# A change to a kernel

A Trainium2 kernel in raw Bass. Each change is traced through the code before it is run; then its result is given, and at the end why.

## The inputs

From the reference program:

~~~python
D_MODEL = 1024
BATCH = 1
SEQ = 256
DEPTH = 1
D_RNN = 1024
RNN_BLOCKS = 8
RNN_BW = D_RNN // RNN_BLOCKS
CONV_W = 4
LRU_C = 8.0
N_HEADS = 8
HEAD_DIM = 128
D_ATTN = N_HEADS * HEAD_DIM
MOBA_BLOCK = 256
MOBA_TOPK = 3
Q_CHUNK = 32
N_BRANCH = 2
D_FF = 2816
FFN_CONV_W = 3
D_IN = 2 * D_RNN + 3 * D_ATTN + N_BRANCH * D_MODEL
EPS = 1e-6
NEG = -1e30
ROPE_THETA = 10000.0
BLOCK = 128
HEAD_DIM_2 = 64
SWA_HEADS = 8
SWA_KV_HEADS = 2
SWA_GROUP = SWA_HEADS // SWA_KV_HEADS
WINDOW = 128
MLA_HEADS = 8
MLA_NOPE_DIM = 64
MLA_ROPE_DIM = 32
MLA_V_DIM = 64
MLA_QK_DIM = MLA_NOPE_DIM + MLA_ROPE_DIM
Q_LORA_RANK = 384
KV_LORA_RANK = 256
D_FF_2 = -(-8 * D_MODEL // (3 * 256)) * 256
IN_SIZES = [
    SWA_HEADS * HEAD_DIM_2,
    SWA_KV_HEADS * HEAD_DIM_2,
    SWA_KV_HEADS * HEAD_DIM_2,
    Q_LORA_RANK,
    KV_LORA_RANK,
    MLA_ROPE_DIM,
    D_MODEL,
    D_MODEL,
]
IN_WIDTH = int(sum(IN_SIZES))
IN_OFFSETS = [int(v) for v in np.cumsum(IN_SIZES)[:-1]]
def setup_inputs(seed=0):
    out = dict(first_inputs(seed))
    for name, value in second_inputs(seed + 1).items():
        if name != "x":
            out[name + "_2"] = value
    return out
def setup_inputs(seed=0):
    import zlib
    import numpy as np
    out = dict(_drawn_inputs(seed))
    spreads = {}
    factors = {'norm1_g': 6.286,
     'conv_b': 3.466,
     'b_r': 8.0,
     'b_i': 8.0,
     'q_norm_g': 8.0,
     'k_norm_g': 8.0,
     'norm2_g': 3.353,
     'ffn_conv_b': 8.0,
     'mix_norm_g_2': 8.0,
     'swa_sinks_2': 165.083,
     'q_norm_g_2': 8.0,
     'kv_norm_g_2': 8.0,
     'ffn_norm_g_2': 13.455,
     'final_norm_g_2': 23.969}
    for name, (base, spread) in spreads.items():
        noise = np.random.default_rng([zlib.crc32(name.encode()), seed]).standard_normal(out[name].shape)
        drawn = base * np.exp(spread * noise) if base else spread * noise
        out[name] = __import__('jax').numpy.asarray(drawn.astype(out[name].dtype))
    for name, factor in factors.items():
        out[name] = (out[name] * factor).astype(out[name].dtype)
    return out
~~~

## The kernel

This version passes the check below. Parts that the changes do not touch are left out, as marked.

~~~python
import numpy as np
import concourse.bass as bass
from concourse import mybir
from contextlib import ExitStack
P = 128
SEQ = 256
HALVES = SEQ // P
D = 1024
KD = D // P
FF = 2816
FT = FF // P
HEADS = 8
SLAB = 2048
WIDE = SLAB // KD
RING = 3
EPS = 1e-6
NEG = -1e30
KW = 4
FKW = 3
D_IN2 = 3488
SEQ_COLS = 1440
QLAT, KVLAT = 384, 256
OFF_KA, OFF_VA, OFF_QL, OFF_KVL, OFF_KR = 512, 640, 768, 1152, 1408
MLA_D, NOPE, ROPE, VD = 96, 64, 32, 64
# ... lines 25 to 27 left out
G1, CONVW, CONVB, BR, BI, LAM, G2, MIXG, FFNG, QLG, KVLG, QG, KG, FCONV, _ = (
# ... lines 29 to 47 left out
PLAN, FFN1, FFN2 = slab_plan()
SLABS = len(PLAN)
STEPS = FF // WIDE
S_XR, S_G, S_RI, S_Q, S_K, S_V, S_GATE, S_PR, S_PA, S_OUT = 0, 4, 8, 9, 13, 17, 21, 29, 33, 37
S_RNN = S_Q + 1
S2_SEQ, S2_GA, S2_UQ, S2_UKV, S2_GB = FFN1 + 33, FFN1 + 39, FFN1 + 43, FFN1 + 45, FFN1 + 46
S2_OSWA, S2_OMLA, S2_OUT = FFN1 + 50, FFN1 + 52, FFN1 + 54
def strip_width(s):
    return SEQ_COLS - 4 * WIDE if S2_GA - 2 <= s < S2_GA else 2 * WIDE
def strip_of(s):
    if S_Q <= s < S_GATE:
        return (s - S_Q) // 2
    if S2_SEQ <= s < S2_GA:
        return (s - S2_SEQ) // 2
    return None
def group_plan():
    groups = []
    for s, (_, kind, _) in enumerate(PLAN):
# ... lines 66 to 74 left out
        elif s == S2_UKV:
            groups += [(s, i, ("dve", "act")[i % 2]) for i in range(4)]
        elif S2_OSWA <= s < S2_OUT:
            groups += [(s, i, "dve") for i in range(2)]
        else:
            groups.append((s, 0, "dve"))
# ... lines 81 to 86 stand in the diff
LAG_S, LAG_E, LAG_N, LAG_PT, LAG_PV = 1, 2, 3, 4, 5
def steps_at(s):
    if S_GATE <= s < S_PR + LAG_PV:
        return [s - S_GATE]
    if S2_GA <= s <= S2_OMLA:
        first = sum(STEPS_AT[:s - S2_GA])
        return [100 + first + i for i in range(STEPS_AT[s - S2_GA])]
# ... lines 94 to 99 left out
def gate_of(s):
    if S2_GA <= s < S2_UQ:
        return s - S2_GA
    if S2_GB <= s < S2_OSWA:
        return s - S2_GB + S2_UQ - S2_GA
    return None
# ... lines 106 to 111 left out
def program(nc, t):
    f32, f32r = mybir.dt.float32, mybir.dt.float32r
    ALU, ACT, AX = mybir.AluOpType, mybir.ActivationFunctionType, mybir.AxisListType.X
    with ExitStack() as ctx:
# ... lines 116 to 122 left out
        pairs = [(sb(f"ahi{i}", [P, KD, SEQ], f32r), sb(f"alo{i}", [P, KD, SEQ], f32r)) for i in range(3)]
        X = sb("x_res", [P, KD, SEQ])
        XA = sb("xa", [P, SLAB])
        GG = sb("gg", [P, SLAB])
        VV = sb("vv", [P, SLAB])
        T0 = sb("gate0", [P, KD, SEQ])
        T1 = sb("gate1", [P, KD, SEQ])
        QK = sb("qk", [P, 2 * SLAB])
# ... lines 131 to 135 left out
        pT = sb("pT", [P, 2, 3 * P])
        masks = sb("masks", [P, 2, 3 * P])
        ident = sb("ident", [P, P])
        ones = sb("ones", [P, P])
# ... lines 140 to 143 left out
        epst = sb("epst", [P, 1])
# ... lines 145 to 147 left out
        sinks = sb("sinks", [P, 2, HEADS])
        rowt = sb("rowt", [1, HEADS])
        root = sb("root", [P, SEQ])
        root2 = sb("root2", [P, 2])
        rstd_bc = sb("rstd_bc", [P, SEQ])
# ... lines 153 to 156 left out
        ss2 = sb("ss2", [P, 2, 2])
# ... lines 158 to 168 left out
        SQ = VV[:, :].rearrange("p (k n) -> p k n", k=KD)
# ... lines 170 to 179 left out
        def kv_parts(bank, h, c):
            src = bank[:, :].rearrange("p (n d) -> p n d", n=4)
            return ((kf[:, h, 4 * c:4 * c + 4, 0:NOPE], src[:, :, 0:NOPE]),
                    (vb[:, h, 4 * VD * c:4 * VD * c + 4 * VD].rearrange("p (n d) -> p n d", n=4), src[:, :, NOPE:P]))
        u2 = QK[:, 0:HALVES * SEQ_COLS].rearrange("p (h d) -> p h d", h=HALVES)
# ... lines 185 to 189 left out
        qbf = XA[:, 0:HALVES * HEADS * MLA_D].rearrange("p (h d) -> p h d", h=HALVES)
        kf = GG[:, 0:HALVES * HEADS * MLA_D].rearrange("p (h n d) -> p h n d", h=HALVES, n=HEADS)
# ... lines 192 to 194 left out
        actf = QK[:, 2048:2560].rearrange("p (m n) -> p m n", m=2)
        act_parts = [tuple(a[:, 2 * i:2 * i + 2, :] for a in pairs[1]) for i in range(2)]
        fing = T0[:, 0:4, :].rearrange("p k n -> p (k n)")
# ... lines 198 to 205 stand in the diff
        hi_ready, lo_ready, down_used = sem("hi_ready"), sem("lo_ready"), sem("down_used")
        group_done = sem("group_done")
        bank_free = {"act": sem("bank_free_act"), "dve": sem("bank_free_dve")}
# ... lines 209 to 213 left out
        h_hi, h_lo, sq_ready, ssum, rms_root, rstd_ready, rms_root2, rstd2_ready = (sem(n) for n in (
# ... lines 215 to 223 left out
        aT, aTe, aS, aM, aE, aN, aPT, aPTe, aPV, aH, aL = (sem(n) for n in (
# ... lines 225 to 227 left out
        rope_q, rope_ka, cq_ss, cq_r, cq_s, cq_T, cq_hi, cq_lo = (sem(n) for n in (
            "rope_q", "rope_ka", "cq_ss", "cq_r", "cq_scaled", "cq_T", "cq_hi", "cq_lo"))
        qb_ready, kv_ready, mla_ready, rope_k = sem("qb_ready"), sem("kv_ready"), sem("mla_ready"), sem("rope_k")
        sink_T, sink_ready = sem("sink_T"), sem("sink_ready")
# ... lines 232 to 260 left out
        def _(sp_eng):
# ... lines 262 to 265 left out
            def load(s):
# ... lines 267 to 277 left out
                if kind == "strip":
                    col, half = arg
                    width = strip_width(s)
                    view = r[:, 0:4 * width].rearrange("p (k n) -> p k n", k=4)
                    src = w.rearrange("(b k a p) n -> b a p k n", b=2, a=2, p=64)[half]
# ... lines 283 to 292 left out
                else:
                    k, width = {"rows4": (4, 512), "rows3": (3, QLAT), "rows2": (2, 1024)}[kind]
                    view = r[:, 0:k * width].rearrange("p (k n) -> p k n", k=k)
                    src = w.rearrange("(k a p) n -> a p k n", a=2, p=64)
                    halves(slot, lambda a: src[a][:, :, arg:arg + width], view)
            def load_cols(s, slot, name, j, free=True):
                if free:
                    e.wait_ge(lo_ready, s - RING + 1)
                src = t[name][0].rearrange("(k a p) n -> a p k n", a=2, p=64)
                view = raw[slot][:, :].rearrange("p (k n) -> p k n", k=KD)
                halves(slot, lambda a: src[a][:, :, bass.ts(j, WIDE)], view)
            def load_down(s, slot, name, j):
                e.wait_ge(lo_ready, s - RING + 1)
                src = t[name][0].rearrange("(j k a p) n -> a p j k n", k=2, a=2, p=64)
# ... lines 307 to 320 left out
            for i in range(2):
                e.dma_start(X[:, 4 * i:4 * i + 4, :], t["xT"][:, 4 * i:4 * i + 4, :]).then_inc(in_x[i], 16)
# ... lines 323 to 329 left out
            e.dma_start(rowt[:, :], t["swa_sinks_2"]).then_inc(in_misc, 16)
# ... lines 331 to 335 left out
            def gains():
                e.wait_ge(m_lo, 2 * (4 - POOL_MERGES))
                e.wait_ge(m_lo_pool, 2 * POOL_MERGES)
                e.dma_start(fing, t["final_norm_g"].rearrange("(a n) -> a n", a=1).to_broadcast([P, D])).then_inc(
# ... lines 340 to 345 left out
            e.wait_ge(out_done, 16 * 2 * HALVES)
        @block.scalar
        def _(e):
            count = [0]
            def link(ins):
                count[0] += 1
                ins.then_inc(act_step, 1)
                e.wait_ge(act_step, count[0])
            def hi(slot, raw_v, used):
# ... lines 355 to 357 left out
                e.activation(whi[slot][:, :], raw[slot][:, :], ACT.Copy).then_inc(hi_ready, 1)
            def pre(s):
                if s < SLABS:
                    hi(s % RING, raw_value(s), used_value(s - RING) if s >= RING else None)
            def free_bank(ins):
                ins.then_inc(bank_free["act"], 1)
            def norm_hi(n, gains, h_dst, chunks):
                for c in chunks:
                    e.wait_ge(*x_value(n, c))
                    e.activation(h_dst[:, c, :], X[:, c, :], ACT.Copy, scale=gains[:, c:c + 1]).then_inc(h_hi, 1)
            def squares(n, i):
                e.activation(SQ[:, 2 * i:2 * i + 2, :], X[:, 2 * i:2 * i + 2, :], ACT.Square).then_inc(sq_ready, 1)
# ... lines 370 to 377 stand in the diff
                if u is not None and not (8 <= u < 16 and u % 2):
                    n_t = t_count(u)
# ... lines 380 to 384 left out
                    if u < 8:
                        e.activation(qT[:, b, :], PST[:, 0:SEQ], ACT.Copy)
                        e.activation(kT[:, b, :], PST[:, SEQ:2 * SEQ], ACT.Copy, scale=qkg[:, :]).then_inc(aTe, 1)
                    else:
                        e.activation(qkT[0:d, b, :, :], PST[0:d, :].rearrange("p (i n) -> p i n", i=2),
                                     ACT.Copy).then_inc(aTe, 1)
                u = unit_of(step - LAG_PT) if step - LAG_PT >= kind_base else None
                if u is not None:
# ... lines 393 to 395 left out
                    e.activation(pT[:, u % 2, :], PSPT[u % 2][:, 0:3 * P], ACT.Copy).then_inc(aPTe, 1)
                u = unit_of(step - LAG_PV) if step - LAG_PV >= kind_base else None
# ... lines 398 to 404 stand in the diff
                    if u >= 3:
                        e.wait_ge(aPT, u - 2)
                    for h in range(HALVES):
                        cols = slice(0, P) if h == 0 else slice(P, 3 * P)
                        if u < 8:
                            scale = cq[:, 0, h, u:u + 1]
                        else:
                            scale = (64 ** -0.5) if u < 16 else MLA_D ** -0.5
                        ins = e.activation(pr[:, u % 3, cols], sm[:, u % 2, cols], ACT.Exp,
                                           bias=nb[:, u % 3, h:h + 1], scale=scale,
                                           accum_out=sums[:, u % 3, h:h + 1])
                    if 8 <= u < 16:
                        hd = swa_head(u)
                        ins = e.activation(esink[:, u % 3, :], nb[:, u % 3, :], ACT.Exp,
                                           bias=sinks[:, 0, hd:hd + 1])
# ... lines 420 to 422 left out
            e.activation(whi[0][:, 0:SLAB // 2], raw[0][:, 0:SLAB // 2], ACT.Copy).then_inc(first_hi, 1)
            e.activation(whi[0][:, SLAB // 2:], raw[0][:, SLAB // 2:], ACT.Copy).then_inc(hi_ready, 1)
# ... lines 425 to 430 left out
            e.activation(sp[:, 1, :], sp[:, 0, :], ACT.Exp, scale=-1.0).then_inc(sp_exp, 1)
            pre(2)
            def xa_parts(s):
                e.wait_ge(xa_ready, s + 1)
                e.activation(pairs[1][0][:, 2 * s:2 * s + 2, :], xa[:, 2 * s:2 * s + 2, :], ACT.Copy).then_inc(xa_hi, 1)
            for s in range(S_XR, S_G):
# ... lines 437 to 439 left out
                e.wait_ge(bank_free["dve"], s + 1)
                for m in range(2):
                    c = 2 * s + m
                    ins = e.activation(xa[:, c, :], xrp[:, s % 2, m, 0:SEQ], ACT.Identity,
                                       scale=pcol[:, CONVW + c:CONVW + c + 1], bias=pcol[:, CONVB + c:CONVB + c + 1])
# ... lines 445 to 447 left out
            for s in range(S_G, S_RI):
# ... lines 449 to 453 left out
                e.wait_ge(bank_free["dve"], s + 1)
                e.activation(gg[:, 2 * i:2 * i + 2, :], gg[:, 2 * i:2 * i + 2, :], ACT.Gelu_apprx_tanh).then_inc(g_ready, 1)
            for i in range(8):
                g = GROUP_OF[(S_RI, i)]
                e.wait_ge(group_done, g + 1)
# ... lines 459 to 465 stand in the diff
            e.wait_ge(sp_ready, 1)
            pre(S_RI + 2)
            pre(S_RI + 3)
            def decays(chunks):
                for m in chunks:
                    e.activation(decay[:, m, :], T0[:, m, :], ACT.Exp, scale=sp[:, 2, m:m + 1], bias=sp[:, 2, m:m + 1])
                    e.activation(T0[:, m, :], T0[:, m, :], ACT.Tanh, scale=sp[:, 7, m:m + 1],
                                 bias=sp[:, 7, m:m + 1]).then_inc(t_ready, 1)
            def evac_strip(s, dst, col):
                g = GROUP_OF[(s, 0)]
                width = strip_width(s)
                e.wait_ge(group_done, g + 1)
                for h, bank in enumerate(strip_banks(strip_of(s))):
                    free_bank(e.activation(dst[:, h, col:col + width], bank[:, 0:width], ACT.Copy,
                                           scale=rstd_sq[:, h:h + 1]))
                e.wait_ge(bank_free["act"], emptied(g)[1])
            def rnn_chunk(m):
                if m >= 2:
                    e.wait_ge(ya_ready, m - 1)
                e.activation(rnn_sq[:, m % 2, :], T0[:, m, :], ACT.Sqrt).then_inc(sqt_ready, 1)
            def head_squares(s, dst, col):
                if strip_of(s):
                    e.wait_ge(head_sums, strip_of(s))
# ... lines 489 to 493 left out
            for s in range(S_Q, S_GATE):
                pre(s + 3)
                which, i = divmod(s - S_Q, 4)
                dst = (q_s, k_s, v_s)[which]
# ... lines 498 to 503 left out
                if s == S_V:
                    e.wait_ge(head_sums, 4)
                    e.activation(rqk[:, :, :, :], ssqk[:, :, :, :], ACT.Sqrt, bias=epst[:, :],
                                 scale=1.0 / P).then_inc(qk_ss, 1)
# ... lines 508 to 513 left out
            e.wait_ge(bank_free["act"], emptied(GROUP_OF[(S_GATE - 1, 0)])[1])
            def gate_tile(i):
                return (T0 if i < 4 else T1)[:, 2 * (i % 4):2 * (i % 4) + 2, :]
            def merge_parts(first, n0):
                def run(i):
                    e.wait_ge(merged, n0 + i + 1)
                    e.activation(pairs[0][0][:, 2 * i:2 * i + 2, :], T0[:, 2 * i:2 * i + 2, :],
                                 ACT.Copy).then_inc(m_hi, 1)
# ... lines 522 to 524 left out
            for s in range(S_GATE, FFN1):
# ... lines 526 to 529 left out
                last = s in (S_OUT - 1, FFN1 - 1)
# ... lines 531 to 540 left out
                if s < S_PR:
                    i = s - S_GATE
                    e.wait_ge(bank_free["dve"], emptied(GROUP_OF[(s, 0)])[1])
                    e.activation(gate_tile(i), gate_tile(i), ACT.Tanh, scale=0.5).then_inc(gate_t, 1)
            def ffn(which, base, n0, func):
                g_up = GROUP_OF[(base, 0)]
                free0 = emptied(g_up)[1]
                def post(j, pre_a, pre_b, pre_c, last=False):
# ... lines 549 to 553 left out
                    else:
                        e.wait_ge(bank_free["dve"], j * 2 + (free0 + 1))
# ... lines 556 to 560 left out
                    if not last and not (isinstance(j, int) and j == 0):
                        e.wait_ge(down_used, j + n0 // STEPS * (STEPS - 1))
                    e.activation(act_parts[last][0], actf, ACT.Copy).then_inc(f_hi, 1)
# ... lines 564 to 573 left out
                last = base + 3 * (STEPS - 1) - 1
# ... lines 575 to 580 left out
            for s in range(S2_SEQ, S2_GA):
# ... lines 582 to 585 left out
                if (s - S2_SEQ) % 2:
                    evac_strip(s, u2, WIDE * (s - S2_SEQ - 1))
            e.wait_ge(bank_free["act"], U2_FREE[5])
            for h in range(HALVES):
                link(e.activation(junk[:, 0:QLAT], u2[:, h, OFF_QL:OFF_QL + QLAT], ACT.Square,
                                  accum_out=ss2[:, 0, h:h + 1]))
                link(e.activation(junk[:, 0:KVLAT], u2[:, h, OFF_KVL:OFF_KVL + KVLAT], ACT.Square,
# ... lines 593 to 605 stand in the diff
                for c in CQ_ROUND[r]:
                    e.activation(pairs[1][0][:, c, :], (PSA, PSPT[0], PSA)[r][:, SEQ * (c % 2):SEQ * (c % 2) + SEQ],
                                 ACT.Copy, scale=pcol[:, QLG + c:QLG + c + 1]).then_inc(cq_hi, 1)
            for s in range(S2_GA, FFN2):
# ... lines 610 to 619 left out
                if s == S2_GA + 2:
                    cq_parts(2)
                if S2_UQ <= s < S2_UKV:
                    for h in range(HALVES):
# ... lines 624 to 635 stand in the diff
                    pre(s + 2)
                last = s in (S2_OUT - 1, FFN2 - 1)
                if S2_OUT <= s < FFN2 - 1:
                    pre(s + 3)
                if S2_OMLA <= s < S2_OUT:
                    for i in range(2):
                        mp2(2 * (s - S2_OMLA) + i)
                if s >= S2_OUT:
                    i = s - S2_OUT
                    norm_hi(3, pcol[:, FFNG:FFNG + KD], pairs[2][0], (2 * i, 2 * i + 1))
# ... lines 646 to 654 stand in the diff
                e.wait_ge(down_bank, 4 + h + 1)
                for c in range(2):
                    ins = e.activation(VV[:, 0:512], ps[2 + 2 * h + c][:, :], ACT.Square,
                                       accum_out=fin[:, 2 * h + c:2 * h + c + 1])
                    link(ins)
                link(e.activation(fin2[:, h:h + 1], fin[:, 2 * h:2 * h + 1], ACT.Identity,
                                  bias=fin[:, 2 * h + 1:2 * h + 2]))
                e.activation(fin2[:, 2 + h:3 + h], fin2[:, h:h + 1], ACT.Sqrt, bias=epst[:, :],
                             scale=1.0 / D).then_inc(fin_root, 1)
        @block.vector
        def _(e):
            count = [0]
            def link(ins):
                count[0] += 1
                ins.then_inc(dve_step, 1)
                e.wait_ge(dve_step, count[0])
# ... lines 671 to 674 left out
            def pre(s):
                if s < SLABS:
                    lo(s, s % RING)
            def bc2(ap, n):
                return ap.unsqueeze(1).to_broadcast([P, n, SEQ])
# ... lines 680 to 685 left out
            def inv(n, seq):
                if seq:
                    e.wait_ge(rms_root2, n // 2 + 1)
                    e.reciprocal(rstd_sq[:, :], root2[:, :]).then_inc(rstd2_ready, 1)
                e.wait_ge(rms_root, n + 1)
                e.reciprocal(rstd_bc[:, :], root[:, :]).then_inc(rstd_ready, 1)
# ... lines 692 to 698 stand in the diff
                u, un, ul = (unit_of(step - lag) if step - lag >= kind_base else None
                             for lag in (LAG_S, LAG_N, LAG_PV))
                if un is not None:
                    e.wait_ge(aE, un + 1)
                    if 8 <= un < 16:
                        link(e.tensor_tensor(sums[:, un % 3, :], sums[:, un % 3, :], esink[:, un % 3, :], ALU.add))
# ... lines 705 to 708 left out
                if u is not None:
# ... lines 710 to 716 left out
                    if u < 8:
                        e.tensor_tensor(nb[:, u % 3, :], mx[:, u % 2, :], cq[:, 1, :, u], ALU.mult).then_inc(aM, 1)
                    elif u < 16:
                        hd = swa_head(u)
                        e.tensor_scalar(nb[:, u % 3, :], mx[:, u % 2, :], -(64 ** -0.5), sinks[:, 1, hd:hd + 1],
                                        ALU.mult, ALU.min).then_inc(aM, 1)
                    else:
                        e.tensor_scalar(nb[:, u % 3, :], mx[:, u % 2, :], -(MLA_D ** -0.5), None,
                                        ALU.mult).then_inc(aM, 1)
# ... lines 726 to 732 stand in the diff
                e.memset(xrp[:, b, :, 0:KW - 1], 0.0)
            e.memset(ones[:, :], 1.0).then_inc(consts, 1)
            e.wait_ge(in_par, 16)
# ... lines 736 to 792 left out
            def rnn_chunk(m):
                e.wait_ge(t_ready, m + 1)
                e.wait_ge(sqt_ready, m + 1)
                if m == 0:
                    e.wait_ge(g_ready, 4)
                if m >= 2:
                    e.wait_ge(ya_lo, m - 1)
                h, root_a, ya = rnn_t[:, 0, :], rnn_t[:, 1, :], rnn_t[:, 2 + m % 2, :]
                a, z = decay[:, m, :], T1[:, m, :]
                e.scalar_tensor_tensor(z, z, 1.0, xa[:, m, :], ALU.add, ALU.mult)
                link(e.scalar_tensor_tensor(root_a, a, 1.0, rnn_sq[:, m % 2, :], ALU.add, ALU.mult))
                link(e.tensor_tensor(z, z, root_a, ALU.mult))
# ... lines 805 to 819 stand in the diff
                    e.tensor_scalar(cq[:, 1], ssqk[:, 0], -(P ** -0.5), None, ALU.mult)
                    for h in range(HALVES):
                        kk = k_s[:, h, :].rearrange("p (n d) -> p n d", n=HEADS)
                        ins = e.tensor_tensor(kk, kk, ssqk[:, 1, h, :].unsqueeze(2).to_broadcast([P, HEADS, P]),
# ... lines 824 to 826 left out
                return (T0 if i < 4 else T1)[:, 2 * (i % 4):2 * (i % 4) + 2, :]
            def gate(s, i):
                normed(GROUP_OF[(s, 0)], gate_tile(i))
# ... lines 830 to 836 stand in the diff
                pass
            def merge(i, n0, cut):
# ... lines 839 to 841 left out
                if i >= POOL_MERGES:
                    e.wait_ge(m_hi, n0 + i + 1)
                    e.tensor_tensor(pairs[0][1][:, tiles, :], T0[:, tiles, :], pairs[0][0][:, tiles, :].bitcast(f32),
                                    ALU.subtract).then_inc(m_lo, 1)
# ... lines 846 to 856 stand in the diff
                if early_att(s):
                    pre(s + 2)
                last = s in (S_OUT - 1, FFN1 - 1)
                cut = nothing if last or early_att(s + 1) else lambda: pre(s + 3)
                if s < S_PR:
                    gate(s, s - S_GATE)
# ... lines 863 to 880 left out
            def ffn(which, base, n0, n):
# ... lines 882 to 892 left out
                def post(j, pre_a, pre_b, pre_c, last=False):
# ... lines 894 to 898 left out
                    dst = upn[:, :, FKW - 1:] if which == 1 else cv
                    e.tensor_tensor(dst, bank_u[:, :].rearrange("p (m n) -> p m n", m=2), bc2(rstd_bc[:, :], 2),
                                    ALU.mult).then_inc(bank_free["dve"], 1)
                    e.wait_ge(bank_free["dve"], j * 2 + free0)
# ... lines 903 to 920 left out
                    e.tensor_tensor(gt, bank_g[:, :].rearrange("p (m n) -> p m n", m=2), bc2(rstd_bc[:, :], 2),
                                    ALU.mult).then_inc(bank_free["dve"], 1)
                    e.wait_ge(bank_free["dve"], j * 2 + (free0 + 1))
# ... lines 924 to 928 left out
                    e.tensor_tensor(act_parts[last][1], actf, act_parts[last][0].bitcast(f32), ALU.subtract).then_inc(f_lo, 1)
# ... lines 930 to 939 left out
                last = base + 3 * (STEPS - 1) - 1
                post(STEPS - 1, lambda: pre(last + 3), lambda: pre(last + 4), lambda: None, True)
            ffn(1, FFN1, 0, 1)
            for b in range(4):
                e.wait_ge(down_bank, b + 1)
                e.tensor_tensor(X[:, 2 * b:2 * b + 2, :], ps[2 + b][:, :].rearrange("p (m n) -> p m n", m=2),
                                X[:, 2 * b:2 * b + 2, :], ALU.add).then_inc(x_ready, 1)
# ... lines 947 to 951 left out
            def rope_queries(a):
                if a == 0:
                    e.wait_ge(in_misc, 16 * 7)
                    e.wait_ge(bank_free["act"], U2_FREE[1])
                src = u2[:, :, 256 * a:256 * a + 256].rearrange("p h (n d) -> p h n d", n=4)
                dst = q_r[:, :, :].rearrange("p h (n b d) -> p h b n d", b=2, d=64)[:, :, a]
# ... lines 958 to 967 left out
                e.tensor_tensor(dst[:, :, :, 32:64], t2, t3, ALU.add).then_inc(rope_q, 1)
            for s in range(S2_SEQ, S2_GA):
                pre(s + 3)
                if s == S2_SEQ + 1:
                    inv(2, True)
                if S2_SEQ + 2 <= s < S2_SEQ + 4:
# ... lines 974 to 979 stand in the diff
                    e.scalar_tensor_tensor(pairs[1][1][:, c, :],
                                           (PSA, PSPT[0], PSA)[r][:, SEQ * (c % 2):SEQ * (c % 2) + SEQ],
                                           pcol[:, QLG + c:QLG + c + 1],
                                           pairs[1][0][:, c, :].bitcast(f32), ALU.mult,
                                           ALU.subtract).then_inc(cq_lo, 1)
# ... lines 985 to 991 stand in the diff
                steps = steps_at(s)
                if s == S2_UKV:
# ... lines 994 to 1042 left out
        def _(e):
            def fold(n):
                for i in range(1, 4):
# ... lines 1046 to 1048 left out
                    e.tensor_tensor(SQ[:, 0:2, :], SQ[:, 0:2, :], SQ[:, 2 * i:2 * i + 2, :], ALU.add).then_inc(folded, 1)
                e.wait_ge(folded, 3 * n + 3)
                e.tensor_tensor(SQ[:, 0, :], SQ[:, 0, :], SQ[:, 1, :], ALU.add).then_inc(sq_fold, 1)
            fold(0)
            for s in range(S_XR, S_G):
                e.wait_ge(xa_hi, s + 1)
                e.tensor_tensor(pairs[1][1][:, 2 * s:2 * s + 2, :], xa[:, 2 * s:2 * s + 2, :],
                                pairs[1][0][:, 2 * s:2 * s + 2, :].bitcast(f32), ALU.subtract).then_inc(xa_lo, 1)
            e.wait_ge(group_done, GROUP_OF[(S_RI, 7)] + 1)
            for m in range(KD):
                ya = rnn_t[:, 2 + m % 2, :]
                e.wait_ge(ya_ready, m + 1)
                e.tensor_copy(pairs[1][0][:, m, :], ya).then_inc(ya_hi, 1)
# ... lines 1062 to 1074 left out
            def link(ins):
                steps[0] += 1
                ins.then_inc(pool_step, 1)
                e.wait_ge(pool_step, steps[0])
# ... lines 1079 to 1095 left out
            e.wait_ge(bank_free["act"], U2_FREE[3])
            for h in range(HALVES):
                src = u2[:, h, OFF_KA:OFF_KA + P].rearrange("p (n d) -> p n d", n=2)
                dst = k_r[:, h, :].rearrange("p (n d) -> p n d", n=2)
                rotate(src[:, :, 0:32], src[:, :, 32:64], dst[:, :, 0:32], dst[:, :, 32:64],
                       ropeA[:, 0, h, :], ropeA[:, 1, h, :], 2, 32, rope_ka if h else None)
            e.wait_ge(bank_free["act"], U2_FREE[5])
            for h in range(HALVES):
                src = u2[:, h, OFF_KR:OFF_KR + ROPE].unsqueeze(1)
                dst = krr[:, h, :].unsqueeze(1)
# ... lines 1106 to 1110 left out
            for i in range(2):
                for h in range(HALVES):
                    e.wait_ge(bank_free["act"], emptied(GROUP_OF[(S2_UQ + i, h)])[1])
                    src = qb[:, h, 4 * i:4 * i + 4]
# ... lines 1115 to 1119 left out
        def _(e):
            def three(out, lhs, rhs, first, last):
                e.matmul(out, lhs[0], rhs[0], start=first, stop=False, skip_group_check=True)
# ... lines 1123 to 1135 stand in the diff
                pass
            def feature_tiles(out, slot, kk, width, act, tiles, k0=0, ready=always):
                for k in range(kk):
                    ready(k)
                    for n, (c, o) in enumerate(tiles):
                        ins = three(out[:, o:o + SEQ], weights(slot, k, slice(c, c + P), width),
# ... lines 1142 to 1151 left out
            def strips(s, act, ready):
                strip, half = strip_of(s), PLAN[s][2][1]
                width = strip_width(s)
                if half == 0 and strip >= 2:
                    e.wait_ge(bank_free["act"], emptied(GROUP_OF[(s - 3, 0)])[1])
                for k in range(4):
                    ready(4 * half + k)
                    for h, out in enumerate(strip_banks(strip)):
                        ins = three(out[:, 0:width], tuple(a[:, 4 * half + k, P * h:P * h + P] for a in act),
                                    weights(s % RING, k, slice(0, width), width), k == 0 and half == 0,
                                    k == 3 and half == 1)
                ins.then_inc(group_done, 1)
            def sums(n, seq):
                e.wait_ge(sq_fold, n + 1)
# ... lines 1166 to 1174 stand in the diff
                if u is not None and not (8 <= u < 16 and u % 2):
                    n_t = t_count(u)
                    if n_t >= 2:
# ... lines 1178 to 1184 stand in the diff
                        e.wait_ge(bank_free["act"], emptied(GROUP_OF[(S2_GA - 1, 0)])[1])
                    if u == 16:
                        e.wait_ge(mla_ready, 1)
                        e.wait_ge(rope_k, 1)
                        for i in (2, 3):
                            who, n = emptied(GROUP_OF[(S2_UKV, i)])
                            e.wait_ge(bank_free[who], n)
                    for h in range(HALVES):
                        for i in range(2):
                            if u < 8:
                                src = (q_s, k_s)[i][:, h, P * u:P * u + P]
                            elif u < 16:
                                c = (u - 8) // 2
                                src = q_r[:, h, P * c:P * c + P] if i == 0 else k_r[:, h, :]
                            else:
                                src = (qb, kf)[i][:, h, u - 16, :]
# ... lines 1201 to 1204 left out
                if u is not None:
                    e.wait_ge(aTe, t_count(u))
                    if u >= 2:
                        e.wait_ge(aM, u - 1)
# ... lines 1209 to 1214 stand in the diff
                u = unit_of(step - LAG_PT) if step - LAG_PT >= kind_base else None
                if u is not None:
                    e.wait_ge(aN, u + 1)
# ... lines 1218 to 1221 left out
                    for i in range(3):
                        ins = e.transpose(PSPT[u % 2][:, P * i:P * i + P], pr[:, u % 3, P * i:P * i + P], ident[:, :])
                    ins.then_inc(aPT, 1)
# ... lines 1225 to 1232 stand in the diff
                        v = [u2[:, h, OFF_VA:OFF_VA + P] for h in range(2)]
# ... lines 1234 to 1242 stand in the diff
                if i < POOL_MERGES:
                    e.wait_ge(m_lo_pool, POOL_MERGES * block + i + 1)
                else:
                    e.wait_ge(m_lo, (4 - POOL_MERGES) * block + i - POOL_MERGES + 1)
            def slab(s, act, layout="feature", ready=always, hook=None):
# ... lines 1248 to 1253 left out
                if kind == "strip":
                    strips(s, act, lambda k: (hook() if hook and k % 4 == 2 else None, ready(k)))
                    return
                n = sum(1 for x in GROUPS if x[0] == s)
# ... lines 1258 to 1267 stand in the diff
                        if hook and (i, k) == (0, 4):
                            hook()
                        if s == 0 and k == KD // 2:
# ... lines 1271 to 1291 left out
            for s in range(S_XR, FFN1):
                if s == S_RI:
                    e.wait_ge(xa_lo, 4)
# ... lines 1295 to 1301 stand in the diff
                    S_PA: lambda k: e.wait_ge(aL, k + 1),
                    S_OUT: lambda k: merge_ready(0, k),
                }.get(s, always)
                act = pairs[1] if s == S_RI or S_PR <= s < S_PA else pairs[2] if S_PA <= s < S_OUT else pairs[0]
                slab(s, act, "position" if S_Q <= s < S_GATE else "feature", ready)
                if s == S_XR:
                    sums(0, True)
            def ffn(which, base, n, n0):
# ... lines 1310 to 1324 left out
                def down(j, s, slot, first=False, last=False):
# ... lines 1326 to 1346 left out
                    ins.then_inc(down_bank if last else down_used, 1)
# ... lines 1348 to 1355 left out
                def step(j, first=False):
                    s = j * 3 + (base - 1)
                    for i in range(2):
                        wide(j, s + i, (base + 2 + i) % RING, i,
                             lambda: e.wait_ge(bank_free["dve"], (j - 1) * 2 + (free0 + i)))
# ... lines 1361 to 1364 left out
                last = base + 3 * STEPS - 1
                down(STEPS - 1, last, last % RING, last=True)
            ffn(1, FFN1, 1, 0)
            def cq_transposes(r):
                e.wait_ge(cq_s, 1)
# ... lines 1370 to 1377 left out
            for s in range(S2_SEQ, FFN2):
                ready = {
# ... lines 1380 to 1382 left out
                    S2_OSWA: lambda k: e.wait_ge(aL, 8 + 2 * k + 2),
# ... lines 1384 to 1415 left out
    before = np.where(k > q, 0.0, NEG)
# ... lines 1417 to 1440 left out
~~~

## The check

Each version is built for the chip and then run in the instruction-level simulator with its race detector on. The run must end, and the outputs must be finite and agree with the reference within bounds. A version can fail by a data race, a semaphore race, a deadlock, NaN or inf, wrong values, a read of memory that it has not written, or a refusal by the build. The simulator fills memory that was never written with NaN and refuses most reads of bytes that still belong to an earlier tile.

## Change 1, to the kernel above

~~~diff
--- before.py
+++ after.py
@@ -81,6 +81,22 @@
     return groups
 GROUPS = group_plan()
 GROUP_OF = {(s, i): g for g, (s, i, _) in enumerate(GROUPS)}
+def bank_plan():
+    banks, last, before = [], {}, []
+    for g, (s, i, _) in enumerate(GROUPS):
+        if strip_of(s) is not None:
+            b = None
+        elif s == S_RI:
+            b = i % 4
+        elif s in (S2_OSWA + 1, S2_OMLA + 1):
+            b = 2 + i
+        else:
+            b = g % 2
+        before.append(last.get(b))
+        banks.append(b)
+        last[b] = g
+    return banks, before
+BANK, BEFORE = bank_plan()
 def emptied(g):
     who = GROUPS[g][2]
     return who, sum(1 for x in GROUPS[:g + 1] if x[2] == who)
@@ -198,8 +214,12 @@
         outp = GG[:, :].rearrange("p (h d) -> p h d", h=HALVES)
         ps = [ctx.enter_context(nc.psum_tensor(f"ps{i}", [P, 512], f32)) for i in range(8)]
         def strip_banks(strip):
-            return (ps[2], ps[3]) if strip % 2 == 0 else (ps[4], ps[5])
+            return (ps[6], ps[7]) if strip % 2 == 0 else (ps[4], ps[5])
         PST, PSS, PSPT, PSPV, PSA, PSB = ps[2], (ps[3], ps[7]), (ps[4], ps[6]), ps[5], ps[6], ps[7]
+        def pv_half(u):
+            return PSPV[:, SEQ * (u % 2):SEQ * (u % 2) + SEQ]
+        def sums_banks(n):
+            return (ps[2], ps[3]) if n == 2 else (PSA, PSB)
         in_x = [sem("in_x0"), sem("in_x1")]
         in_par, in_misc, in_fing, out_done = sem("in_par"), sem("in_misc"), sem("in_fing"), sem("out_done")
         raw_in = [sem(f"raw_in{i}") for i in range(RING)]
@@ -370,8 +390,8 @@
             def roots(n, seq):
                 e.wait_ge(ssum, n + 1)
                 if seq:
-                    e.activation(root2[:, :], PSB[:, 0:2], ACT.Sqrt, bias=epst[:, :], scale=1.0 / D).then_inc(rms_root2, 1)
-                e.activation(root[:, :], PSA[:, 0:SEQ], ACT.Sqrt, bias=epst[:, :], scale=1.0 / D).then_inc(rms_root, 1)
+                    e.activation(root2[:, :], sums_banks(n)[1][:, 0:2], ACT.Sqrt, bias=epst[:, :], scale=1.0 / D).then_inc(rms_root2, 1)
+                e.activation(root[:, :], sums_banks(n)[0][:, 0:SEQ], ACT.Sqrt, bias=epst[:, :], scale=1.0 / D).then_inc(rms_root, 1)
             def att(step):
                 kind_base = 0 if step < 100 else 100
                 u = unit_of(step)
@@ -398,7 +418,7 @@
                 if u is not None:
                     e.wait_ge(aPV, u + 1)
                     rows, chunk = yb_place(u)
-                    e.activation(pairs[2][0][rows, chunk, :], PSPV[rows, 0:SEQ], ACT.Copy).then_inc(aH, 1)
+                    e.activation(pairs[2][0][rows, chunk, :], pv_half(u)[rows, :], ACT.Copy).then_inc(aH, 1)
                 u = unit_of(step - LAG_E) if step - LAG_E >= kind_base else None
                 if u is not None:
                     e.wait_ge(aM, u + 1)
@@ -459,7 +479,7 @@
                 for m in range(2):
                     blk = 2 * (i % 4) + m
                     dst = (T0 if i < 4 else T1)[:, blk, :]
-                    ins = e.activation(dst, ps[g % 2][:, SEQ * m:SEQ * m + SEQ], ACT.Tanh, scale=0.5,
+                    ins = e.activation(dst, ps[BANK[g]][:, SEQ * m:SEQ * m + SEQ], ACT.Tanh, scale=0.5,
                                        bias=halfb[:, 8 * (i // 4) + blk:8 * (i // 4) + blk + 1])
                 free_bank(ins)
             e.wait_ge(bank_free["act"], 8)
@@ -593,13 +613,6 @@
                                   accum_out=ss2[:, 1, h:h + 1]))
             e.activation(r2[:, 0, :], ss2[:, 0, :], ACT.Sqrt, bias=epst[:, :], scale=1.0 / QLAT)
             e.activation(r2[:, 1, :], ss2[:, 1, :], ACT.Sqrt, bias=epst[:, :], scale=1.0 / KVLAT).then_inc(cq_ss, 1)
-            e.wait_ge(cq_r, 1)
-            for h in range(HALVES):
-                e.activation(u2[:, h, OFF_QL:OFF_QL + QLAT], u2[:, h, OFF_QL:OFF_QL + QLAT], ACT.Copy,
-                             scale=ss2[:, 0, h:h + 1])
-                ins = e.activation(u2[:, h, OFF_KVL:OFF_KVL + KVLAT], u2[:, h, OFF_KVL:OFF_KVL + KVLAT], ACT.Copy,
-                                   scale=ss2[:, 1, h:h + 1])
-            ins.then_inc(cq_s, 1)
             mp2 = merge_parts(S2_OMLA, 4)
             def cq_parts(r):
                 e.wait_ge(cq_T, r + 1)
@@ -624,12 +637,12 @@
                         g = GROUP_OF[(s, h)]
                         e.wait_ge(group_done, g + 1)
                         i = s - S2_UQ
-                        free_bank(e.activation(qbf[:, h, QLAT * i:QLAT * i + QLAT], ps[g % 2][:, 0:QLAT], ACT.Copy))
+                        free_bank(e.activation(qbf[:, h, QLAT * i:QLAT * i + QLAT], ps[BANK[g]][:, 0:QLAT], ACT.Copy))
                 if s == S2_UKV:
                     for i in (1, 3):
                         g = GROUP_OF[(s, i)]
                         e.wait_ge(group_done, g + 1)
-                        for dst, src in kv_parts(ps[g % 2], i // 2, 1):
+                        for dst, src in kv_parts(ps[BANK[g]], i // 2, 1):
                             ins = e.activation(dst, src, ACT.Copy)
                         free_bank(ins)
                 if S2_UQ <= s <= S2_UKV:
@@ -646,9 +659,9 @@
                     squares(3, i)
                 if last:
                     pre(s + 3)
-                if gate_of(s) is not None:
-                    i = gate_of(s)
-                    e.wait_ge(bank_free["dve"], emptied(GROUP_OF[(s, 0)])[1])
+                if gate_of(s - 1) is not None:
+                    i = gate_of(s - 1)
+                    e.wait_ge(bank_free["dve"], emptied(GROUP_OF[(s - 1, 0)])[1])
                     e.activation(gate_tile(i), gate_tile(i), ACT.Tanh, scale=0.5).then_inc(gate_t, 1)
             ffn(2, FFN2, STEPS, ACT.Silu)
             for h in range(HALVES):
@@ -692,7 +705,7 @@
                 e.wait_ge(rstd_ready, n + 1)
             def normed(g, dst):
                 e.wait_ge(group_done, g + 1)
-                e.tensor_tensor(dst, ps[g % 2][:, :].rearrange("p (m n) -> p m n", m=2), bc2(rstd_bc[:, :], 2),
+                e.tensor_tensor(dst, ps[BANK[g]][:, :].rearrange("p (m n) -> p m n", m=2), bc2(rstd_bc[:, :], 2),
                                 ALU.mult).then_inc(bank_free["dve"], 1)
             def att(step):
                 kind_base = 0 if step < 100 else 100
@@ -726,7 +739,7 @@
                 if ul is not None:
                     e.wait_ge(aH, ul + 1)
                     rows, chunk = yb_place(ul)
-                    e.tensor_tensor(pairs[2][1][rows, chunk, :], PSPV[rows, 0:SEQ],
+                    e.tensor_tensor(pairs[2][1][rows, chunk, :], pv_half(ul)[rows, :],
                                     pairs[2][0][rows, chunk, :].bitcast(f32), ALU.subtract).then_inc(aL, 1)
             e.memset(epst[:, :], EPS)
             for b in range(2):
@@ -805,15 +818,22 @@
                 link(e.tensor_tensor_scan(h, a, z, 0.0, ALU.mult, ALU.add))
                 e.scalar_tensor_tensor(ya, h, 0.5, gg[:, m, :], ALU.mult, ALU.mult).then_inc(ya_ready, 1)
             for s in range(S_Q, S_GATE):
-                pre(s + 3)
-                if 0 <= s - S_RNN < KD:
-                    rnn_chunk(s - S_RNN)
+                if s != S_V:
+                    pre(s + 3)
+                    if 0 <= s - S_RNN < KD:
+                        rnn_chunk(s - S_RNN)
                 if s <= S_V and s > S_Q and (s - S_Q) % 2 == 0:
                     strip = strip_of(s - 1)
                     e.wait_ge(head_sq, strip + 1)
                     e.reduce_sum(ssqk[:, strip // 2, :, 4 * (strip % 2):4 * (strip % 2) + 4],
                                  sq_heads[:, :, :].rearrange("p h (n d) -> p h n d", n=4), AX).then_inc(head_sums, 1)
+                if s == S_V:
+                    pre(s + 3)
+                    rnn_chunk(s - S_RNN)
                 if s == S_V + 1:
+                    e.wait_ge(sink_T, 1)
+                    link(e.tensor_copy(sinks[:, 0, :], PST[:, 8:8 + HEADS]))
+                    e.tensor_scalar(sinks[:, 1, :], sinks[:, 0, :], -1.0, None, ALU.mult).then_inc(sink_ready, 1)
                     e.wait_ge(qk_ss, 1)
                     link(e.reciprocal(ssqk[:, :, :, :], rqk[:, :, :, :]))
                     e.tensor_scalar(cq[:, 0], ssqk[:, 0], P ** -0.5, None, ALU.mult)
@@ -830,7 +850,7 @@
             def branch(g, tiles, dst):
                 e.wait_ge(group_done, g + 1)
                 e.scalar_tensor_tensor(dst[:, tiles, :], dst[:, tiles, :], 1.0,
-                                       ps[g % 2][:, :].rearrange("p (m n) -> p m n", m=2),
+                                       ps[BANK[g]][:, :].rearrange("p (m n) -> p m n", m=2),
                                        ALU.add, ALU.mult).then_inc(bank_free["dve"], 1)
                 e.wait_ge(bank_free["dve"], emptied(g)[1])
             def nothing():
@@ -846,11 +866,8 @@
             def residual(s, i):
                 g = GROUP_OF[(s, 0)]
                 e.wait_ge(group_done, g + 1)
-                e.scalar_tensor_tensor(X[:, 2 * i:2 * i + 2, :], ps[g % 2][:, :].rearrange("p (m n) -> p m n", m=2),
+                e.scalar_tensor_tensor(X[:, 2 * i:2 * i + 2, :], ps[BANK[g]][:, :].rearrange("p (m n) -> p m n", m=2),
                                        0.5, X[:, 2 * i:2 * i + 2, :], ALU.mult, ALU.add).then_inc(bank_free["dve"], 1)
-            e.wait_ge(sink_T, 1)
-            link(e.tensor_copy(sinks[:, 0, :], PSB[:, 8:8 + HEADS]))
-            e.tensor_scalar(sinks[:, 1, :], sinks[:, 0, :], -1.0, None, ALU.mult).then_inc(sink_ready, 1)
             for s in range(S_GATE, FFN1):
                 for step in steps_at(s):
                     att(step)
@@ -974,6 +991,12 @@
                     rope_queries(s - S2_SEQ - 2)
             e.wait_ge(cq_ss, 1)
             e.reciprocal(ss2[:, :, :], r2[:, :, :]).then_inc(cq_r, 1)
+            e.wait_ge(cq_r, 1)
+            for h in range(HALVES):
+                for i, off, width in ((0, OFF_QL, QLAT), (1, OFF_KVL, KVLAT)):
+                    ins = e.tensor_scalar(u2[:, h, off:off + width], u2[:, h, off:off + width], ss2[:, i, h:h + 1],
+                                          None, ALU.mult)
+            ins.then_inc(cq_s, 1)
             def cq_parts(r):
                 e.wait_ge(cq_hi, (2, 4, 5)[r])
                 for c in CQ_ROUND[r]:
@@ -985,7 +1008,7 @@
             def kv_evac(i):
                 g = GROUP_OF[(S2_UKV, i)]
                 e.wait_ge(group_done, g + 1)
-                for dst, src in kv_parts(ps[g % 2], i // 2, 0):
+                for dst, src in kv_parts(ps[BANK[g]], i // 2, 0):
                     ins = e.tensor_copy(dst, src)
                 ins.then_inc(bank_free["dve"], 1)
             for s in range(S2_GA, FFN2):
@@ -1123,13 +1146,16 @@
                 e.matmul(out, lhs[0], rhs[1], start=False, stop=False, skip_group_check=True)
                 return e.matmul(out, lhs[1], rhs[0], start=False, stop=last, skip_group_check=True)
             def bank_ready(g):
-                if GROUPS[g][0] in (S_GATE, S_GATE + 1):
-                    e.wait_ge(bank_free["act"], emptied(GROUP_OF[(S_RI, 6 + GROUPS[g][0] - S_GATE)])[1])
-                elif GROUPS[g][0] in (S2_GA, S2_GA + 1):
-                    e.wait_ge(bank_free["dve"], emptied(GROUP_OF[(FFN1, 2 * STEPS - 2 + GROUPS[g][0] - S2_GA)])[1])
-                elif g >= 2:
-                    who, n = emptied(g - 2)
+                s, i = GROUPS[g][:2]
+                if BANK[g] < 2 and g >= 2:
+                    who, n = emptied(BEFORE[g])
                     e.wait_ge(bank_free[who], n)
+                elif s == S_RI and i >= 4:
+                    e.wait_ge(bank_free["act"], emptied(GROUP_OF[(S_RI, i - 4)])[1])
+                elif s == S2_OSWA + 1:
+                    e.wait_ge(aM, 22 + i)
+                elif s == S2_OMLA + 1:
+                    e.wait_ge(bank_free["dve"], emptied(GROUP_OF[(S2_OSWA + 1, i)])[1])
             def weights(slot, k, cols, width):
                 return tuple(w[slot][:, width * k:width * (k + 1)][:, cols] for w in (whi, wlo))
             def always(k):
@@ -1166,9 +1192,9 @@
                 e.wait_ge(consts, 1)
                 if seq:
                     for h in range(HALVES):
-                        e.matmul(PSB[:, h:h + 1], SQ[:, 0, P * h:P * h + P], ones[:, 0:1], start=True, stop=True,
+                        e.matmul(sums_banks(n)[1][:, h:h + 1], SQ[:, 0, P * h:P * h + P], ones[:, 0:1], start=True, stop=True,
                                  skip_group_check=True)
-                e.matmul(PSA[:, 0:SEQ], ones[:, :], SQ[:, 0, :], start=True, stop=True).then_inc(ssum, 1)
+                e.matmul(sums_banks(n)[0][:, 0:SEQ], ones[:, :], SQ[:, 0, :], start=True, stop=True).then_inc(ssum, 1)
             def att(step):
                 kind_base = 0 if step < 100 else 100
                 u = unit_of(step)
@@ -1178,7 +1204,7 @@
                         e.wait_ge(aTe, n_t - 1)
                     if u == 0:
                         e.wait_ge(qk_scaled, 1)
-                        e.wait_ge(bank_free["act"], emptied(GROUP_OF[(S_GATE - 3, 0)])[1])
+                        e.wait_ge(sink_ready, 1)
                     if u == 8:
                         e.wait_ge(rope_q, 2)
                         e.wait_ge(rope_ka, 1)
@@ -1209,6 +1235,8 @@
                     b = tbuf(u)
                     rows = slice(0, P) if u < 8 else slice(64 * (u % 2), 64 * (u % 2) + 64) if u < 16 \
                         else slice(0, MLA_D)
+                    if u == 1:
+                        e.wait_ge(bank_free["act"], emptied(GROUP_OF[(S_GATE - 3, 0)])[1])
                     e.matmul(PSS[u % 2][:, 0:P], qT[rows, b, 0:P], kT[rows, b, 0:P], start=True, stop=True)
                     e.matmul(PSS[u % 2][:, P:3 * P], qT[rows, b, P:SEQ], kT[rows, b, :], start=True,
                              stop=True).then_inc(aS, 1)
@@ -1225,8 +1253,8 @@
                 u = unit_of(step - LAG_PV) if step - LAG_PV >= kind_base else None
                 if u is not None:
                     e.wait_ge(aPTe, u + 1)
-                    if u >= 1:
-                        e.wait_ge(aL, u)
+                    if u >= 2:
+                        e.wait_ge(aL, u - 1)
                     if u < 8:
                         v = [v_s[:, h, P * u:P * u + P] for h in range(2)]
                     elif u < 16:
@@ -1234,9 +1262,9 @@
                     else:
                         c = (u - 16) // 2
                         v = [vb[:, h, P * c:P * c + P] for h in range(2)]
-                    e.matmul(PSPV[:, 0:SEQ], v[0], pT[:, u % 2, 0:SEQ], start=True, stop=False,
+                    e.matmul(pv_half(u)[:, 0:SEQ], v[0], pT[:, u % 2, 0:SEQ], start=True, stop=False,
                              skip_group_check=True)
-                    e.matmul(PSPV[:, P:SEQ], v[1], pT[:, u % 2, SEQ:3 * P], start=False, stop=True,
+                    e.matmul(pv_half(u)[:, P:SEQ], v[1], pT[:, u % 2, SEQ:3 * P], start=False, stop=True,
                              skip_group_check=True).then_inc(aPV, 1)
             def merge_ready(block, k):
                 i = k // 2
@@ -1258,10 +1286,10 @@
                 for i in range(n):
                     g = GROUP_OF[(s, i)]
                     bank_ready(g)
-                    out = ps[g % 2]
+                    out = ps[BANK[g]]
                     steps = steps_at(s)
                     def at(k, steps=steps, i=i):
-                        places = [(0, 0), (0, 4) if n == 1 else (1, 0)]
+                        places = [(0, 2), (0, 5)] if s == S2_GB else [(0, 0), (0, 4) if n == 1 else (1, 0)]
                         for place, step in zip(places, steps):
                             if place == (i, k):
                                 att(step)
@@ -1295,7 +1323,8 @@
                 if s == S_V:
                     e.wait_ge(in_misc, 16 * 7)
                     e.wait_ge(rstd_ready, 1)
-                    e.matmul(PSB[:, 8:8 + HEADS], ones[0:1, :], rowt[:, :], start=True, stop=True).then_inc(sink_T, 1)
+                    e.wait_ge(bank_free["act"], emptied(GROUP_OF[(S_RI, 7)])[1])
+                    e.matmul(PST[:, 8:8 + HEADS], ones[0:1, :], rowt[:, :], start=True, stop=True).then_inc(sink_T, 1)
                 ready = {
                     S_XR: lambda k: e.wait_ge(h_lo, k + 1),
                     S_PR: lambda k: e.wait_ge(ya_lo, k + 1),
~~~

### Trace

1. Hunks in order.
- `bank_plan`: `BANK[g]` is None for strips, `i % 4` for S_RI, `2 + i` for S2_OSWA+1 and S2_OMLA+1, else `g % 2`. `BEFORE[g]` is the last group on that bank.
- `strip_banks`: even strips move from ps[2], ps[3] to ps[6], ps[7]. New `pv_half(u)` (halves of ps[5]) and `sums_banks(n)` (ps[2], ps[3] for n == 2).
- ACT `roots` and PE `sums` use `sums_banks`.
- ACT and DVE `att` read `pv_half`. PE writes it, and its `aL` wait goes from `u` to `u - 1`.
- Every `ps[g % 2]` becomes `ps[BANK[g]]`.
- The u2 scaling, with `cq_r` and `cq_s`, moves from ACT to DVE.
- The second-layer gate Tanh is delayed by one slab.
- DVE at S_V: `reduce_sum` comes before `pre` and `rnn_chunk`. The sinks copy moves to S_V+1 and reads PST.
- `bank_ready` is rewritten.
- PE `att`: u == 0 waits on `sink_ready`; the old `bank_free["act"]` wait moves to u == 1 before the score matmul.
- `places` changes for S2_GB.
- The sink matmul moves to PST, behind a wait on S_RI group 7.

2. `pv_half`, addresses. PSPV is ps[5], shape [128, 512] f32, which is 2 KiB per partition, one bank. Even u uses columns 0:256 (bytes 0 to 1023). Odd u uses columns 256:512 (bytes 1024 to 2047). Both halves lie in the same bank. The PE writes `pv_half(u)[:, 0:SEQ]` on all 128 partitions, so it touches all four quadrants.

3. `pv_half`, ordering. The readers of unit u are ACT (`e.wait_ge(aPV, u + 1)`, Copy, `then_inc(aH, 1)`) and DVE (`e.wait_ge(aH, ul + 1)`, subtract, `then_inc(aL, 1)`). ACT and DVE on one unit remain ordered by `aH`. The PE waits per unit:
- u = 0: `aPTe >= 1` only.
- u = 1: `aPTe >= 2`, and no `aL` wait, since `u >= 2` is false.
- u = 2: `aPTe >= 3`, `aL >= 1` (unit 0 drained).
- u = 7: `aPTe >= 8`, `aL >= 6` (unit 5 drained).
- u = 23: `aL >= 22` (unit 21 drained).

Same bytes: unit u overwrites the half of unit u-2, and `aL >= u - 1` covers that. The byte hazard is closed by that wait.

4. Same bank: is the PE write of unit u ordered against the reads of unit u-1 in the other half? Take u = 1, at PE step 6. `aPTe >= 2` comes from ACT's `pT` copy at step 5 (`unit_of(step - LAG_PT)` = 1). In ACT's `att(5)` that copy is issued before the LAG_PV block, which reads `pv_half(0)`. So `aPTe >= 2` does not cover that read.

The other printed PE waits before PV(1) follow.
- `aTe >= t_count(5)` at step 6 is ACT's first block of step 5, also earlier than the PV read.
- `aM >= 4` is `nb` of unit 3, from DVE step 4.
- `aN >= 3` (unit 2) comes from the `un` block of DVE step 5, which stands before the `ul` block of that step.
- `bank_ready` for slab 27 waits on the gate of slab 25 (step 4), before DVE step 5.

None of these follows DVE's subtract of unit 0 at step 5. In the other direction, that subtract waits only on `aH >= 1`, which does not involve PV(1). PE lines 1201-1204, 1218-1221 and 1248-1253 are left out. The printed wait that ordered this pair, `e.wait_ge(aL, u)`, is the one removed. The Trainium skill, "PSUM — Partial Sum Buffer", states that two engines on one bank and quadrant collide even at disjoint columns, and that the guard belongs on the bank, not on the address. The PE write to ps[5] columns 256:512 is unordered against the ACT and DVE reads of columns 0:256. The same holds for every u from 1 to 23. This is a PSUM bank conflict.

5. Written-bits in ps[5]. Unit u's `start=True` matmul clears the bits of the whole bank and sets columns 0:256 of its half. The `start=False` matmul into P:SEQ of that half follows directly in PE order. Unit u-1's group is already complete and its data are kept, so the sums stay correct.

6. `bank_ready`. For strips `BANK[g]` is None, but `slab` returns after `strips(...)`, before `bank_ready`. For banks 0 and 1:
- g = 2 gives BEFORE 0.
- S_RI groups are g = 8..15: g = 8 gives 6, g = 9 gives 7, g = 12 gives 8, g = 13 gives 9.
- i = 2, 3 are first uses of ps[2], ps[3]; i = 6, 7 wait on i - 4.
- The first gates get BEFORE 12 or 13, with ACT as the emptier.

`BEFORE` is not None for any g >= 2 on these banks. S2_OMLA+1 waits for the DVE evacuation of the same bank's S2_OSWA+1 group.

7. S2_OSWA+1 into ps[2], ps[3]. For i = 0, `aM >= 22` is unit 21's `nb`, while PST (ps[2]) is read by ACT up to unit 23. The score matmul of unit 23 waits on `aTe`, which would cover this if it is issued earlier; `STEPS_AT` is left out. For i = 1, ps[3] is PSS[0], last used by unit 22, and `aM >= 23` matches it. The ps[2] case stays open.

8. Even strips on ps[6], ps[7]. `sums(0, True)` writes PSA and PSB at S_XR, and ACT `roots(0)` reads them. The first strip is at S_Q. The PE's S_RI groups wait on `xa_lo >= 4` and on ACT evacuations; the position of `roots(0)` is left out. In layer 2, `sums(2)` moves to ps[2], ps[3], which hold the FFN down result read by the DVE residual; `sq_fold` derives from squares of the updated X, which orders it. The last even strip of layer 1 (slabs 17, 18) is emptied at group (S_GATE-3) = 18, and the u == 1 wait protects PSS[1] = ps[7]. PSPT[1] = ps[6] is written later on the PE. PSS[0] = ps[3] was last read at S_RI group 7, which the wait at S_V covers.

9. Sinks. The PE at slab 17 waits on `in_misc`, `rstd_ready` and S_RI group 7, which also covers group 6 on ps[2]. It then increments `sink_T`. DVE at slab 18 copies PST[:, 8:16], links, and increments `sink_ready`. The u == 0 transposes into PST wait on `sink_ready >= 1`. DVE reaches slab 18 through `pre(21)`, which does not need PE slab 21, so no cycle forms.

10. DVE reorder at S_V: `S_RNN` = 10, so `rnn_chunk(7)` at s = 17 is in range. `head_sq >= 4` is now waited on before `pre(20)`; ACT waits on `head_sums >= 4` at the same slab, and no printed line makes `head_sq` depend on slab 20.

11. u2 scaling on DVE. `e.wait_ge(cq_r, 1)` orders the pointer scalar `ss2` after the reciprocal. `cq_ss` follows ACT's linked squares of u2. `cq_s` sits on the last of four in-order instructions, and the operands are SBUF f32.

12. Delayed gates. `gate_of(s - 1)` reaches 7 at s = S2_OSWA, inside the loop, so all eight increments of `gate_t` occur. Gate 7's consumer is in slab S2_OMLA or later. `places` (0, 2), (0, 5) both lie within k = 0..7 of S2_GB.

13. Weighing. The bank conflict of step 4 follows from the printed lines and exists as a missing order on every schedule. It first arises at unit 1 of the first attention, PE step 6, before the open point of step 7. Values, shapes and semaphore counts otherwise hold. The remaining doubt is whether the detector tracks PSUM by bytes only, in which case step 3 would clear it. The forecast is a data race in the form of a conflict on bank ps[5].

Verdict before the run: it fails with a data race (chance of passing: 27 in 100).

### Result

The version failed with a data race.

~~~text
PsumBankConflict: PSUM bank conflict (core 0): PE WRITE(ps5) and the earlier Activation READ(ps5) both use PSUM bank 5, partitions 0-31, and nothing orders them: the earlier instruction is Activation instruction #148 and engine PE is only synchronized with Activation instructions through #147.
Prior Instruction I-654 : ACT Activation wait:S[att_PV]>=1 out=[dt.float32r@ahi2_set:[[2048, 128], [1, 256]]] in=[dt.float32@ps5_set:[[512, 128], [1, 256]], 0, 1, 0] func=ActivationFunctionType.Copy  update:S[yb_hi]++1
Current Instruction I-3910 :  PE Matmult wait:S[att_PT_out]>=2 out=[dt.float32@ps5_set+256:[[512, 128], [1, 256]]] in=[dt.float32@pT_set+384:[[768, 128], [1, 256]], dt.float32@vv_set+128:[[2048, 128], [1, 128]]] start_tensor_calc=True stop_tensor_calc=False tile_size=(128, 128) tile_position=(0, 0) 
~~~

## Trying a fix

Step 4 of the trace found this fault: PE I-3910 writes `ps5_set+256`, unit 1's half, while Activation #148 (I-654) reads unit 0's half, and PE is synchronized only through #147. The repair must order each write after both reads of the previous unit; every bank has a role, so `aL >= u` returns.

~~~diff
--- before.py
+++ after.py
@@ -1254,6 +1254,6 @@
                 if u is not None:
                     e.wait_ge(aPTe, u + 1)
-                    if u >= 2:
-                        e.wait_ge(aL, u - 1)
+                    if u >= 1:
+                        e.wait_ge(aL, u)
                     if u < 8:
                         v = [v_s[:, h, P * u:P * u + P] for h in range(2)]
~~~

`aL >= u` follows DVE's subtract of unit u-1, which itself follows ACT's copy through `aH`, so all 23 later units are ordered on ps[5]. The wait names a previous step, as in the passing kernel, so a new cycle is unlikely. The halves stay. The remaining risk is a fault this one hid, chiefly in the bank moves around S2_OSWA+1, the sinks or the delayed gates, where some lines are left out. Chance of passing: 77 in 100.

The patched version passed the check.

The pass confirms that restoring `aL >= u` orders each write to ps[5] after both reads of the previous unit; the patched version was not run on a chip. It is a cure that adds only the order the bank needs. It gives up the overlap of one unit's matmuls with the previous unit's reads, so the alternating halves remain without that use. The run tested no other hunk alone.

## Why change 1 failed

The rule comes from the Trainium skill, "PSUM — Partial Sum Buffer": two engines on one bank and quadrant collide even at disjoint columns. Before the change, `e.wait_ge(aL, u)` protected the bank, because DVE raises `aL` after waiting on `aH`, which follows ACT's read.

By that page a chip would be harmed whenever the two accesses overlap in time: `PSUM_COLLISION`, status 1004, and wrong data for the reader (not run).

The trace in hindsight. Step 4 decided it and named the reported pair.

One claim in step 4 is likely false: "The same holds for every u from 1 to 23". Unit 8 is ordered if slab S_PA runs all eight k, because `S_PA: lambda k: e.wait_ge(aL, k + 1)` then reaches `aL >= 8` at k = 7, after unit 7's reads.

The message settles the doubt of step 13: the detector reports a conflict on the bank although the bytes are disjoint. Step 7's open point, `e.wait_ge(aM, 22 + i)` on ps[2], stands unchanged in the patched version, and the simulator reported nothing there.

Steps 6, 7, 8, 10 and 12 rested partly on left-out lines: group counts, `STEPS_AT`, the place of `roots(0)`, `head_sq`, and gate 7's consumer.

To carry over. When a change double-buffers a PSUM output by columns and relaxes a wait, compute whether both halves share a 2 KiB bank and a quadrant. If they do, the accesses of different engines must still be ordered, the write of one half against the reads of the other.
